# A change to a kernel

A Trainium2 kernel in raw Bass. Each change is traced through the code before it is run; then its result is given, and at the end why.

## The inputs

From the reference program:

~~~python
D_MODEL = 1024
BATCH = 1
SEQ = 256
DEPTH = 2
CHUNK = 128
A_GROUPS = 4
A_GROUP_DIM = 128
A_WIDTH = A_GROUPS * A_GROUP_DIM
B_HEADS = 4
B_HEAD_DIM = 128
B_WIDTH = B_HEADS * B_HEAD_DIM
B_ROT = B_HEAD_DIM // 4
IDX_HEADS = 4
IDX_DIM = 64
IDX_ROT = IDX_DIM // 4
TOPK_MAX = 256
Q_BLOCK = 128
C_WIDTH = 512
CONV_WIDTH = 3
N_BRANCH = 3
D_IN = 2 * A_WIDTH + 3 * B_WIDTH + IDX_HEADS * IDX_DIM + IDX_DIM + IDX_HEADS + 3 * C_WIDTH + N_BRANCH * D_MODEL
N_GROUPS = 4
EXP_PER_GROUP = 8
N_EXPERTS = N_GROUPS * EXP_PER_GROUP
TOP_K_EXP = 2
D_FF_EXPERT = 512
MOE_BLOCK = 128
ROPE_THETA = 500000.0
EPS = 1e-6
NEG = -1e30
kernel_name = "hybrid_gmlp_dsa_shortconv_hiermoe"
_drawn_inputs = setup_inputs
def setup_inputs(seed: int = 0) -> dict:
    key = jax.random.key(seed)
    ks = jax.random.split(key, 20)
    f32 = jnp.float32
    nrm = lambda k, shape, scale: jax.random.normal(k, shape, f32) * scale
    return {
        "x": nrm(ks[0], (BATCH, SEQ, D_MODEL), 1.0),
        "positions": jnp.broadcast_to(jnp.arange(SEQ, dtype=jnp.int32), (BATCH, SEQ)),
        "norm_mix_g": 1.0 + nrm(ks[1], (DEPTH, D_MODEL), 0.02),
        "norm_ffn_g": 1.0 + nrm(ks[2], (DEPTH, D_MODEL), 0.02),
        "norm_final_g": 1.0 + nrm(ks[3], (D_MODEL,), 0.02),
        "w_in": nrm(ks[4], (DEPTH, D_MODEL, D_IN), D_MODEL ** -0.5),
        "gmlp_ws": nrm(ks[5], (DEPTH, A_GROUPS, CHUNK, CHUNK), CHUNK ** -0.5),
        "gmlp_b": 1.0 + nrm(ks[6], (DEPTH, A_GROUPS, CHUNK), 0.02),
        "conv_w": nrm(ks[7], (DEPTH, CONV_WIDTH, C_WIDTH), CONV_WIDTH ** -0.5),
        "w_proj_a": nrm(ks[8], (DEPTH, A_WIDTH, D_MODEL), A_WIDTH ** -0.5),
        "w_proj_b": nrm(ks[9], (DEPTH, B_WIDTH, D_MODEL), B_WIDTH ** -0.5),
        "w_proj_c": nrm(ks[10], (DEPTH, C_WIDTH, D_MODEL), C_WIDTH ** -0.5),
        "w_out": nrm(ks[11], (DEPTH, D_MODEL, D_MODEL), D_MODEL ** -0.5),
        "router_group_w": nrm(ks[12], (DEPTH, D_MODEL, N_GROUPS), D_MODEL ** -0.5),
        "router_group_b": nrm(ks[13], (DEPTH, N_GROUPS), 0.01),
        "router_expert_w": nrm(ks[14], (DEPTH, D_MODEL, N_EXPERTS), D_MODEL ** -0.5),
        "router_expert_b": nrm(ks[15], (DEPTH, N_EXPERTS), 0.01),
        "expert_w_gate": nrm(ks[16], (DEPTH, N_EXPERTS, D_MODEL, D_FF_EXPERT), D_MODEL ** -0.5),
        "expert_w_up": nrm(ks[17], (DEPTH, N_EXPERTS, D_MODEL, D_FF_EXPERT), D_MODEL ** -0.5),
        "expert_w_down": nrm(ks[18], (DEPTH, N_EXPERTS, D_FF_EXPERT, D_MODEL), D_FF_EXPERT ** -0.5),
    }
def setup_inputs(seed=0):
    import zlib
    import numpy as np
    out = dict(_drawn_inputs(seed))
    spreads = {}
    factors = {'norm_final_g': 3.0, 'gmlp_b': 3.575, 'router_group_b': 6.879, 'router_expert_b': 5.078}
    for name, (base, spread) in spreads.items():
        noise = np.random.default_rng([zlib.crc32(name.encode()), seed]).standard_normal(out[name].shape)
        drawn = base * np.exp(spread * noise) if base else spread * noise
        out[name] = __import__('jax').numpy.asarray(drawn.astype(out[name].dtype))
    for name, factor in factors.items():
        out[name] = (out[name] * factor).astype(out[name].dtype)
    return out
~~~

## The kernel

This version passes the check below. Parts that the changes do not touch are left out, as marked.

~~~python
from contextlib import ExitStack
import numpy as np
import concourse.bass as bass
from concourse import mybir
P = 128
ALU = mybir.AluOpType
ACT = mybir.ActivationFunctionType
AX = mybir.AxisListType
F32 = mybir.dt.float32
F32R = mybir.dt.float32r
I32 = mybir.dt.int32
U32 = mybir.dt.uint32
# ... lines 13 to 21 left out
def build_trunk(nc, x_in, positions, norm_mix_g, norm_ffn_g, norm_final_g, w_in, gmlp_ws, gmlp_b, conv_w,
                w_proj_a, w_proj_b, w_proj_c, w_out, router_group_w, router_group_b,
                router_expert_w, router_expert_b, expert_w_gate, expert_w_up, expert_w_down, out):
    _, S, D = x_in.shape
    DEPTH, _, D_IN = w_in.shape
    NT = S // P
    KC = D // P
    HEADS, HD = 4, P
# ... lines 30 to 34 left out
    CONV = conv_w.shape[1]
    NG = router_group_w.shape[2]
    NE = router_expert_w.shape[2]
    EPG = NE // NG
    FF = expert_w_gate.shape[3]
    FC = FF // P
# ... lines 41 to 51 left out
    N_ROUTE = NG + NE
# ... lines 53 to 63 left out
    G_QI, G_Q, G_K, G_V, G_VA, G_U, G_CX, G_CC, G_CB = range(9)
# ... lines 65 to 69 left out
    def out_of(half):
        return "out", half
    STEPS = list(range(9))
    for half in range(2):
        STEPS += [gate_of(b, half) for b in BRANCHES] + [proj_of(b, half) for b in BRANCHES]
    STEPS += [out_of(0), out_of(1)]
    RESULT = {step: n for n, step in enumerate(STEPS)}
    N_RESULTS = len(STEPS)
# ... lines 78 to 90 left out
    RAW0, RAWS = 12, 6
# ... lines 92 to 112 left out
    with ExitStack() as ctx:
        place = {}
        def sb(name, shape, dt=F32):
            place[name] = -(-nc.sbuf_base // 32) * 32, shape
            return ctx.enter_context(nc.sbuf_tensor(name, shape, dt))
# ... lines 118 to 122 left out
        def sem(name):
            return ctx.enter_context(nc.semaphore(name))
        psA, psB, psC, psD = psum("psA"), psum("psB"), psum("psC"), psum("psD")
# ... lines 126 to 130 left out
        xn = sb("xn", [P, NT * D])
        hT = sb("hT", [P, KC, S])
# ... lines 133 to 194 left out
        gfin = hT[:, :, :].rearrange("p c s -> p (c s)")[:, 0:D]
        ident = sb("ident", [P, P])
        before = sb("before", [P, P])
        ones = sb("ones", [P, P])
        before_r = sb("before_r", [P, P], F32R)
        ones_r = sb("ones_r", [P, P], F32R)
        causal = sb("causal", [P, S])
# ... lines 202 to 209 stand in the diff
        g_ffn = sb("g_ffn", [P, KC])
        rg_all = sb("rg_all", [P, DEPTH, KC, NG])
        re_all = sb("re_all", [P, DEPTH, KC, NE])
        rgb_all = sb("rgb_all", [P, DEPTH, NG])
        reb_all = sb("reb_all", [P, DEPTH, NE])
        r_w = sb("r_w", [P, KC, N_ROUTE])
        r_b = sb("r_b", [P, N_ROUTE])
# ... lines 217 to 248 left out
        def part(n):
# ... lines 250 to 276 left out
        staged = [sem(f"staged{s}") for s in range(RAWS)]
        x_landed = sem("x_landed")
        pos_landed = sem("pos_landed")
        rows_landed = sem("rows_landed")
        router_landed = sem("router_landed")
# ... lines 282 to 290 left out
        hT_ps = sem("hT_ps")
# ... lines 292 to 297 left out
        logit_ps = sem("logit_ps")
        pT_ps = sem("pT_ps")
# ... lines 300 to 305 stand in the diff
        selT_ps = sem("selT_ps")
        hidT_ps = sem("hidT_ps")
# ... lines 308 to 310 left out
        xn_act = sem("xn_act")
        hT_act = sem("hT_act")
# ... lines 313 to 320 left out
        kT_act = sem("kT_act")
        exp_act = sem("exp_act")
# ... lines 323 to 328 stand in the diff
        silu_act = sem("silu_act")
        hidT_act = sem("hidT_act")
# ... lines 331 to 336 left out
        layer_params = sem("layer_params")
        inv_dve = sem("inv_dve")
        rstd_dve = sem("rstd_dve")
        xn_dve = sem("xn_dve")
        hT_dve = sem("hT_dve")
# ... lines 342 to 344 left out
        dve_out = sem("dve_out")
# ... lines 346 to 350 left out
        probs = sem("probs")
        v_normed = sem("v_normed")
# ... lines 353 to 358 stand in the diff
        over_known = sem("over_known")
        sel_ready = sem("sel_ready")
# ... lines 361 to 366 left out
        on_act = [n for n, step in enumerate(STEPS) if n <= G_U or is_gate(step)]
        on_dve = [n for n in range(N_RESULTS) if n not in on_act]
# ... lines 369 to 371 left out
        def wait_used(eng, l, i):
            if i in HALF_USES:
                eng.wait_ge(half_used, l * len(HALF_USES) + HALF_USES.index(i) + 1)
            else:
                eng.wait_ge(mixed, l * N_RESULTS + RESULT[USES[i][0]] + 1)
# ... lines 377 to 384 left out
        def sync_program(sp):
            with nc.allow_non_contiguous_dma(reason="256 positions"):
                sp.dma_start(pos_i[:, :], positions.rearrange("a (t p) -> p (a t)", p=P)).then_inc(pos_landed, 16)
# ... lines 388 to 394 stand in the diff
                def load(src, s, words, done_sem):
                    dst = slot(s, words)
                    if len(src.shape) == 3:
                        dst = dst.rearrange("p (c n) -> p c n", c=src.shape[1])
                    sp.dma_start(dst, src).then_inc(done_sem, 16)
                def load_mix(i):
                    if i >= RAWS:
                        wait_used(sp, l, i - RAWS)
                    elif l:
                        sp.wait_ge(pair_freed, ((l - 1) * MAIN_PAIRS + LAST - 1) * STAGES
# ... lines 405 to 416 left out
                    src = w.rearrange("l (c p) n -> l p c n", p=P)[l:l + 1, :, 4 * half:4 * half + 4, col:col + n]
                    load(src.rearrange("l p c n -> p (l c) n"), raw_slot(i), 4 * n, staged[raw_slot(i) - RAW0])
                def load_part(p, experts, s):
                    k, j = p // QB, p % QB
                    e = experts[j]
                    if k < 4:
                        w = (expert_w_gate, expert_w_up)[k % 2]
                        src = w.rearrange("l e (p c) n -> (l e) p (c n)", c=KC)[
                            bass.ds(e, 1), :, SLOT * (k // 2):SLOT * (k // 2 + 1)]
                    else:
                        src = expert_w_down.rearrange("l e (p c) n -> (l e) p (c n)", c=FC)[
                            bass.ds(e, 1), :, SLOT * (k - 4):SLOT * (k - 3)]
                    load(src.rearrange("e p n -> (e p) n"), s, SLOT, landed[s])
# ... lines 430 to 432 left out
                def load_ahead(s):
                    if l:
                        sp.wait_ge(pair_freed, done * STAGES)
# ... lines 436 to 441 stand in the diff
                        sp.dma_start(ws_raw[:, :, :], gmlp_ws.rearrange("l g t s -> l t g s")[
                            l:l + 1].rearrange("l t g s -> t (l g) s")).then_inc(ws_landed, 16)
                        sp.dma_start(bs_all[:, :], gmlp_b.rearrange("l g t -> l (g t)")[
                            l:l + 1].to_broadcast([P, WB])).then_inc(ws_landed, 16)
                    if USES[i] in ((G_CC, 0), (G_CB, 0)):
                        load_ahead((G_CC, G_CB).index(USES[i][0]))
                    if USES[i][1] == 0 and USES[i][0] in [gate_of(b, 1) for b in BRANCHES]:
                        if USES[i][0][1] == BRANCHES[0]:
                            sp.wait_ge(yaT_done, l + 1)
                            sp.wait_ge(pT_ps, l * 2 + 2)
                            sp.wait_ge(dve_out, l * len(on_dve) + 1 + on_dve.index(G_CB))
                        load_ahead(EARLY_AT + BRANCHES.index(USES[i][0][1]))
                def load_raw(i):
                    wait_used(sp, l, i)
                    load_main(raw_slot(i))
                def load_high(i):
                    wait_used(sp, l, i)
                    load_main(high_slot(i))
                load_raw(MIX_SLOTS - 6)
                sp.wait_ge(merged_done, l * 2 + 2)
# ... lines 462 to 464 left out
                sp.wait_ge(merged_ps, l * 2 + 2)
# ... lines 466 to 469 left out
                for n in range(SLOTS, MAIN_SLOTS):
                    i, p = (n - SLOTS) // PAIR_SLOTS, (n - SLOTS) % PAIR_SLOTS
                    if p % QB == 0:
                        sp.wait_ge(pair_freed, (done + i) * STAGES + p // QB + 1)
                        alone(sp)
                    load_main(n)
                sp.wait_ge(pairs_known, l + 2)
                sp.wait_ge(over_known, l + 1)
                alone(sp)
                over_next = sp.value_load(pairs_i[0:1, bass.ds(l + 1, 1)], min_val=0, max_val=(l + 1) * OVER_BLOCKS // QB)
                end = over_next + (l + 1) * MAIN_PAIRS
                with sp.If(over_next > over):
                    with sp.Fori(0, nc.s_assert_within(over_next - over, 0, OVER_BLOCKS // QB)) as i:
                        experts = [sp.value_load(over_i[0:1, bass.ds(i * QB + j, 1)], min_val=0, max_val=NE - 1)
                                   for j in range(QB)]
                        for p in range(PAIR_SLOTS):
                            if p % QB == 0:
# ... lines 487 to 508 stand in the diff
            gp.memset(ident[:, :], 0.0).then_inc(zeroed, 1)
            gp.memset(before[:, :], 0.0).then_inc(zeroed, 1)
# ... lines 511 to 528 left out
            for l in range(DEPTH):
                pool.wait_ge(wsT_act, l + 1)
                alone(pool)
                gp.affine_select(out=wsT[:, :, :], in_=wsT[:, :, :], compare_op=ALU.is_ge, fill=0.0, base=0,
# ... lines 533 to 539 stand in the diff
            def sqrt_table():
                sc.activation(spare[:, :], ones[:, 0:1], ACT.Sqrt)
            for l in range(DEPTH):
                over = over_next if l else 0
                start = over + l * MAIN_PAIRS
                def even_bank(ps, b, dst, gain):
                    for c in range(2):
                        ins = sc.activation(dst[:, 2 * b + c, :], ps[:, b % 2, c * S:(c + 1) * S], ACT.Copy,
                                            scale=gain[:, 2 * b + c:2 * b + c + 1])
                    ins.then_inc(hT_act, 1)
                def mixing_norm():
# ... lines 551 to 553 left out
                    sc.activation(xn[:, 0:D], x[:, 0, :], ACT.Square, accum_out=ss[:, 0:1]).then_inc(ss_act, 1)
                    root_of(0)
                    high(unit_slots(0)[0])
                    act.wait_ge(rstd_dve, l * 2 + 1)
                    sc.activation(xn[:, 0:D], x[:, 0, :], ACT.Copy, scale=rstd[:, 0:1]).then_inc(xn_act, 1)
# ... lines 559 to 576 stand in the diff
                                            x[:, t, :].rearrange("p (q c) -> p c q", c=KC), ACT.Copy, scale=rstd[:, t:t + 1])
                    ins.then_inc(xn_act, 1)
                def high(*uses):
                    for i in uses:
# ... lines 581 to 583 left out
                        sc.activation(high_and_low(i)[0], mix_slot(i), ACT.Copy).then_inc(high_act, 1)
# ... lines 585 to 587 left out
                def merged_part(half):
                    act.wait_ge(merged_ps, l * 2 + half + 1)
                    sc.activation(merged_high[:, 4 * half:4 * half + 4, :].rearrange("p (b c) s -> p b (c s)", b=2),
                                  (psC, psD)[half][:, :, :], ACT.Copy).then_inc(merged_act, 1)
                def result(n):
                    act.wait_ge(mixed, l * N_RESULTS + n + 1)
                    return (psA, psB)[n % 2]
                mixing_norm()
                high(*unit_slots(1))
                ps = result(G_QI)
                sc.activation(idx[:, :, 0:320], ps[:, :, 0:320], ACT.Copy)
                sc.activation(idx[:, :, 384:388], ps[:, :, 320:324], ACT.Copy).then_inc(act_out, 1)
                high(*unit_slots(2))
                sc.activation(q_tok, result(G_Q)[:, :, :], ACT.Copy).then_inc(act_out, 1)
                act.wait_ge(idxT_ps, l + 1)
                sc.activation(qiT[:, :, :], psC[:, 0, :].rearrange("p (a s) -> p a s", a=2), ACT.Copy)
                sc.activation(kiT[:, :], psC[:, 1, 0:S], ACT.Copy).then_inc(idxT_act, 1)
                high(*unit_slots(3))
                sc.activation(k_tok, result(G_K)[:, :, :], ACT.Copy).then_inc(act_out, 1)
# ... lines 607 to 616 left out
                sc.activation(v_tok, result(G_V)[:, :, :], ACT.Copy).then_inc(act_out, 1)
                high(*unit_slots(5))
                act.wait_ge(qT_ps, l + 1)
                sc.activation(qT.rearrange("p (b h) s -> p b (h s)", b=2), psD[:, :, :], ACT.Copy).then_inc(qT_act, 1)
                sc.activation(vg[:, :, :], result(G_VA)[:, :, :], ACT.Gelu_apprx_tanh).then_inc(act_out, 1)
                high(*unit_slots(6))
                act.wait_ge(kT_ps, l + 1)
                sc.activation(kT.rearrange("p (b h) s -> p b (h s)", b=2), psC[:, :, :], ACT.Copy).then_inc(kT_act, 1)
# ... lines 625 to 638 left out
                sc.activation(pT[:, 1:3, :, :].rearrange("p k h q -> p k (h q)"), psC[:, :, :], ACT.Copy).then_inc(pT_act, 1)
                high(*unit_slots(10))
                act.wait_ge(ybT_ps, l + 1)
                sc.activation(ybT[:, :, :].rearrange("p (b h) s -> p b (h s)", b=2), psD[:, :, :], ACT.Copy).then_inc(ybT_act, 1)
                act.wait_ge(wsT_ps, l + 1)
                sc.activation(wsT[:, :, :].rearrange("p h s -> p (h s)"), psC[:, 0, :], ACT.Copy).then_inc(wsT_act, 1)
                act.wait_ge(dve_out, l * len(on_dve) + 1 + on_dve.index(G_CB))
                sc.activation(branch_high[2][:, :, :], ycT[:, :, :], ACT.Copy).then_inc(branch_act, 1)
# ... lines 647 to 669 left out
                def pair(g):
# ... lines 671 to 680 left out
                    sc.activation(hidT.rearrange("p c n -> p (c n)"), psD[:, 0, :], ACT.Copy).then_inc(hidT_act, 1)
                    act.wait_ge(pair_freed, g * STAGES + STAGES)
                    for n in range(2):
                        sc.activation(y_high[:, n, :], psC[:, n, :], ACT.Copy).then_inc(y_act, 1)
# ... lines 685 to 694 left out
            sc.activation(xn[:, 0:D], x[:, 0, :], ACT.Square, accum_out=ss[:, 0:1]).then_inc(ss_act, 1)
            act.wait_ge(inv_dve, 3 * DEPTH + 1)
            sc.activation(rstd[:, :], inv[:, :], ACT.Sqrt).then_inc(root, 1)
        def vector_program(dve):
# ... lines 699 to 727 left out
            v.tensor_copy(cols[:, :], psD[:, 1, 0:cols.shape[1]]).then_inc(setup_done, 1)
# ... lines 729 to 738 left out
            for l in range(DEPTH):
# ... lines 740 to 749 left out
                        high_part, low_part = high_and_low(i)
                        v.tensor_tensor(low_part, mix_slot(i), high_part, ALU.subtract).then_inc(low_dve, 1)
# ... lines 752 to 761 stand in the diff
                    link(v.tensor_tensor_reduce(xn[:, D:2 * D], x[:, 1, :], x[:, 1, :], 1.0, 0.0, ALU.mult, ALU.add, ss[:, 1:2]))
                    dve.wait_ge(ss_act, l * 2 + which + 1)
                    variance(ss[:, :], 1.0 / D, link)
                def mixing_norm():
# ... lines 766 to 768 left out
                    v.tensor_scalar(xn[:, D:2 * D], x[:, 1, :], rstd[:, 1:2], None, ALU.mult).then_inc(xn_dve, 1)
                    parameters()
# ... lines 771 to 777 stand in the diff
                                                         g_mix[:, m:m + 1], hT_high[:, m, :], ALU.mult, ALU.subtract)
                        ins.then_inc(hT_dve, 1)
# ... lines 780 to 789 stand in the diff
                    dve.wait_ge(mixed, l * N_RESULTS + n + 1)
                    return (psA, psB)[n % 2]
                dve.wait_ge(x_landed, 16 * NT)
                mixing_norm()
                def rope(view, cos_t, sin_t, heads, half):
# ... lines 795 to 797 left out
                    cb = cos_t.unsqueeze(2).to_broadcast([P, NT, heads, half])
# ... lines 799 to 805 left out
                dve.wait_ge(act_out, l * len(on_act) + 1 + on_act.index(G_QI))
# ... lines 807 to 812 left out
                dve.wait_ge(act_out, l * len(on_act) + 1 + on_act.index(G_Q))
                rope(q_tok.rearrange("p t (h w) -> p t h w", h=HEADS), cos[:, :, :], sin[:, :, :], HEADS, ROT).then_inc(q_roped, 1)
                low(*unit_slots(3))
                dve.wait_ge(act_out, l * len(on_act) + 1 + on_act.index(G_K))
# ... lines 817 to 833 left out
                dve.wait_ge(act_out, l * len(on_act) + 1 + on_act.index(G_VA))
# ... lines 835 to 842 left out
                for b, pr, nk in ((0, p0, P), (1, rel, S)):
                    dve.wait_ge(logit_ps, l * 2 + b + 1)
                    if b == 0:
                        src = psD[:, 0, :].rearrange("p (h s) -> p h s", h=HEADS)
                        link(v.scalar_tensor_tensor(pr[:, :, 0:nk], src, LOGIT_SCALE,
                                                    maskb[:, b:b + 1, 0:nk].to_broadcast([P, HEADS, nk]), ALU.mult, ALU.add))
                    else:
                        for r in range(2):
                            src = psC[:, r, :].rearrange("p (h s) -> p h s", h=2)
# ... lines 852 to 859 left out
                v.tensor_copy(zz, result(G_CX)[:, :, :].rearrange("p b (m s) -> p b m s", m=2)).then_inc(dve_out, 1)
                dve.wait_ge(dve_out, l * len(on_dve) + 1 + on_dve.index(G_CX))
# ... lines 862 to 871 left out
                ps = result(G_CC)
                v.tensor_tensor(zz, ps[:, :, :].rearrange("p b (m s) -> p b m s", m=2), zz, ALU.mult).then_inc(dve_out, 1)
                dve.wait_ge(dve_out, l * len(on_dve) + 1 + on_dve.index(G_CC))
# ... lines 875 to 884 left out
                ps = result(G_CB)
                v.tensor_tensor(ycT[:, :, :].rearrange("p (b m) s -> p b (m s)", b=2), ps[:, :, :],
                                tmp[:, :].rearrange("p (b n) -> p b n", b=2), ALU.mult).then_inc(dve_out, 1)
# ... lines 888 to 897 left out
                dve.wait_ge(act_out, l * len(on_act) + 1 + on_act.index(G_U))
# ... lines 899 to 917 left out
                for half in range(2):
                    dst = merged[:, :, 512 * half:512 * half + 512]
                    t2 = tmp[:, :].rearrange("p (b n) -> p b n", b=2)
                    for i, branch in enumerate(BRANCHES):
                        n = RESULT[proj_of(branch, half)]
                        gate = gates[:, branch].rearrange("p (b h) s -> p b (h s)", b=2)
                        dve.wait_ge(act_out, l * len(on_act) + 1 + on_act.index(RESULT[gate_of(branch, half)]))
                        v.tensor_tensor(dst if i == 0 else t2, result(n)[:, :, :], gate, ALU.mult).then_inc(dve_out, 1)
                        dve.wait_ge(dve_out, l * len(on_dve) + 1 + on_dve.index(n))
# ... lines 927 to 940 left out
                low(*unit_slots(19))
                merged_part(1)
# ... lines 943 to 957 stand in the diff
                    ins = v.max(gtop[:, t, :], glog[:, t, :])
                link(ins, True)
# ... lines 960 to 962 left out
                v.tensor_tensor(ex[:, :, 0:NG], glog[:, :, 0:NG], gtop[:, :, 0:1].to_broadcast([P, NT, NG]), ALU.subtract)
                link(v.tensor_copy(gidx[:, :], gtop_i[:, :, 0]))
                for t in range(NT):
                    ins = v.tensor_scalar(gpen[:, t, :], iota[:, 0:NG], gidx[:, t:t + 1], NEG, ALU.not_equal, ALU.mult)
# ... lines 967 to 976 left out
                v.tensor_tensor(ex[:, :, NG:NG + 1], etop[:, :, 1:2], etop[:, :, 0:1], ALU.subtract).then_inc(route_args, 1)
# ... lines 978 to 982 left out
                v.tensor_tensor(member[:, :, :], oh0[:, :, :], oh1[:, :, :], ALU.add).then_inc(members, 1)
# ... lines 984 to 996 left out
                def choose_weights(i):
                    blk = i * QB
                    v.tensor_copy(ident_w[:, P:].rearrange("p (t h j) -> p t h j", t=NT, h=2),
                                  wt_parts[:, :, :, bass.ds(blk, QB)]).then_inc(pair_w_ready, 1)
# ... lines 1001 to 1009 left out
                def gathered(g):
                    for b in range(2):
                        dve.wait_ge(gather_ps, g * 2 + b + 1)
                        v.tensor_tensor(xT[:, 4 * b:4 * b + 4, :], psA[:, b, :].rearrange("p (c n) -> p c n", c=4),
                                              g_ffn[:, 4 * b:4 * b + 4].unsqueeze(2).to_broadcast([P, 4, P]), ALU.mult).then_inc(xT_done, 1)
                def add_rows(g, last=False):
                    for t in range(NT):
                        dve.wait_ge(scatter_ps[t], g + 1)
                        v.tensor_tensor(x[:, t, :].rearrange("p (b n) -> p b n", b=2), x[:, t, :].rearrange("p (b n) -> p b n", b=2),
                                        (psB if last and t else psA)[:, :, :], ALU.add).then_inc(x_added, 1)
# ... lines 1020 to 1023 left out
                def pair_rest(g, gather_next, beside_down=None):
                    dve.wait_ge(pair_freed, g * STAGES + 4)
                    dve.wait_ge(silu_act, g + 1)
                    v.scalar_tensor_tensor(hid, silu, slot_w, psB[:, 1, :], ALU.mult, ALU.mult).then_inc(hid_done, 1)
# ... lines 1028 to 1031 left out
                    for n in range(2):
                        dve.wait_ge(y_act, g * 2 + n + 1)
                        v.tensor_tensor(y_low[:, n, :], psC[:, n, :], y_high[:, n, :], ALU.subtract).then_inc(y_dve, 1)
                def pair_count():
# ... lines 1036 to 1043 left out
                    v.tensor_copy(pairs_i[:, bass.ds(l + 1, 1)], pairs_f[:, :]).then_inc(pairs_known, 1)
                def overflow_experts():
                    src, dst = cumA, cumB
                    for s in (1, 2, 4, 8, 16):
                        link(v.tensor_tensor(dst[:, 16:], src[:, 16:], src[:, 16 - s:16 + NE - s], ALU.add))
                        src, dst = dst, src
# ... lines 1050 to 1093 left out
            last(v.tensor_tensor_reduce(xn[:, D:2 * D], x[:, 1, :], x[:, 1, :], 1.0, 0.0, ALU.mult, ALU.add, ss[:, 1:2]))
            dve.wait_ge(ss_act, 2 * DEPTH + 1)
            variance(ss[:, :], 1.0 / D, last)
            last(newton_step(3 * DEPTH + 1, last))
            dve.wait_ge(gfin_landed, 16)
            for t in range(NT):
                v.scalar_tensor_tensor(xn[:, t * D:(t + 1) * D], x[:, t, :], rstd[:, t:t + 1], gfin[:, :],
                                       ALU.mult, ALU.mult).then_inc(final_done, 1)
# ... lines 1102 to 1108 stand in the diff
            for l in range(DEPTH):
                over = over_next if l else 0
                done = over + l * MAIN_PAIRS
# ... lines 1112 to 1115 left out
                def product(o, xs, ws, weights_stationary, start, stop):
                    for i, (a, b) in enumerate(TERMS):
# ... lines 1118 to 1120 left out
                def free_result(n):
                    if n < 2:
                        return
                    if n - 2 in on_act:
                        pe.wait_ge(act_out, l * len(on_act) + 1 + on_act.index(n - 2))
                    else:
                        pe.wait_ge(dve_out, l * len(on_dve) + 1 + on_dve.index(n - 2))
# ... lines 1128 to 1145 stand in the diff
                    n = N_IDX if step == G_QI else WB
                    ps = (psA, psB)[RESULT[step] % 2]
                    free_result(RESULT[step])
                    if token_major(step):
                        for i in range(2):
                            w = split(USE[step, i])
# ... lines 1152 to 1158 stand in the diff
                            ins.then_inc((half_used, mixed)[i], 1)
                        return
                    w = [split(USE[step, i]) for i in range(2)]
                    for m in range(4):
                        for c in range(KC):
                            ins = product(ps[:, m // 2, (m % 2) * S:(m % 2 + 1) * S], [h[:, c, :] for h in (hT_high, hT_low)],
                                          [wp[:, c % 4, m * P:(m + 1) * P] for wp in w[c // 4]], True, c == 0, c == KC - 1)
# ... lines 1166 to 1182 left out
                def head_transposes(src, ps, ready, freed, done_sem):
# ... lines 1184 to 1218 left out
                def spatial_transposes():
                    pe.wait_ge(ws_landed, l * 32 + 32)
                    for h in range(HEADS):
                        ins = te.transpose(psC[:, 0, h * P:(h + 1) * P], ws_raw[:, h, :], ident[:, :])
                    ins.then_inc(wsT_ps, 1)
                def spatial():
                    pe.wait_ge(tri_done, l + 1)
                    pe.wait_ge(v_normed, l + 1)
                    for h in range(HEADS):
                        for t in range(NT):
# ... lines 1229 to 1235 stand in the diff
                group(G_K)
                index_scores()
                group(G_V)
                head_transposes(q_tok, psD, q_roped, lambda: pe.wait_ge(rel_act, l * 2 + 1), qT_ps)
                group(G_VA)
                head_transposes(k_tok, psC, k_roped, lambda: pe.wait_ge(rel_act, l * 2 + 2), kT_ps)
# ... lines 1242 to 1261 left out
                def project(branch, half):
                    pe.wait_ge(branch_low_dve, l * 3 + BRANCHES.index(branch) + 1)
# ... lines 1264 to 1280 left out
                for part in range(2):
                    for half in range(2):
                        n = RESULT[out_of(half)]
                        w = split(USE[out_of(half), part])
                        if part == 0:
                            free_result(n)
                        if half == 0:
                            pe.wait_ge(merged_low_dve, l * 2 + part + 1)
                        for t in range(NT):
                            for c in range(4):
                                m = 4 * part + c
# ... lines 1292 to 1319 stand in the diff
                    if s in OVER_SLOTS:
                        count = count + over
                    pe.wait_ge(landed[s], count * 16)
                    return s
                def gather(b):
                    for c in range(4 * b, 4 * b + 4):
                        for t in range(NT):
                            o = t * D + c * P
# ... lines 1328 to 1348 left out
                def scatter(g, t, last=False):
                    ps = psB if last and t else psA
# ... lines 1351 to 1388 left out
                pe.wait_ge(xn_act, l * 2 + 2)
# ... lines 1390 to 1439 left out
~~~

## The check

Each version is built for the chip and then run in the instruction-level simulator with its race detector on. The run must end, and the outputs must be finite and agree with the reference within bounds. A version can fail by a data race, a semaphore race, a deadlock, NaN or inf, wrong values, a read of memory that it has not written, or a refusal by the build. The simulator fills memory that was never written with NaN and refuses most reads of bytes that still belong to an earlier tile.

## Change 1, to the kernel above

~~~diff
--- before.py
+++ after.py
@@ -202,8 +202,9 @@
         iota = sb("iota", [P, NE])
         slots1 = sb("slots1", [P, BLK])
         thresholds = sb("thresholds", [P, S // BLK - 1])
-        rows = sb("rows", [DEPTH * (KC + CONV * 4), P])
-        cols = sb("cols", [P, DEPTH * (KC + CONV * 4)])
+        FFN_COLS = DEPTH * (KC + CONV * 4)
+        rows = sb("rows", [FFN_COLS + DEPTH * KC, P])
+        cols = sb("cols", [P, FFN_COLS + DEPTH * KC])
         g_mix = sb("g_mix", [P, KC])
         w_conv = sb("w_conv", [P, CONV * 4])
         g_ffn_all = sb("g_ffn_all", [P, DEPTH, KC])
@@ -300,6 +301,8 @@
         ybT_ps = sem("ybT_ps")
         wsT_ps = sem("wsT_ps")
         vm_ps = sem("vm_ps")
+        out_ps = sem("out_ps")
+        routeT_ps = sem("routeT_ps")
         route_ps = sem("route_ps")
         rank_ps = sem("rank_ps")
         gather_ps = sem("gather_ps")
@@ -323,6 +326,7 @@
         pT_act = sem("pT_act")
         ybT_act = sem("ybT_act")
         wsT_act = sem("wsT_act")
+        routeT_act = sem("routeT_act")
         route_exp = sem("route_exp")
         trig_act = sem("trig_act")
         selT_act = sem("selT_act")
@@ -353,6 +357,8 @@
         yaT_done = sem("yaT_done")
         ycT_done = sem("ycT_done")
         merged_done = sem("merged_done")
+        x_mixed = sem("x_mixed")
+        routeT_dve = sem("routeT_dve")
         route_args = sem("route_args")
         members = sem("members")
         pairs_known = sem("pairs_known")
@@ -388,7 +394,8 @@
             for t in range(NT):
                 sp.dma_start(x[:, t, :], x_in[0, t * P:(t + 1) * P, :]).then_inc(x_landed, 16)
             sp.dma_start(rows[0:DEPTH * KC, :], norm_mix_g.rearrange("l (c p) -> (l c) p", p=P)).then_inc(rows_landed, 16)
-            sp.dma_start(rows[DEPTH * KC:, :], conv_w.rearrange("l k (c p) -> (l k c) p", p=P)).then_inc(rows_landed, 16)
+            sp.dma_start(rows[DEPTH * KC:FFN_COLS, :], conv_w.rearrange("l k (c p) -> (l k c) p", p=P)).then_inc(rows_landed, 16)
+            sp.dma_start(rows[FFN_COLS:, :], norm_ffn_g.rearrange("l (c p) -> (l c) p", p=P)).then_inc(rows_landed, 16)
             for l in range(DEPTH):
                 over = over_next if l else 0
                 done = over + l * MAIN_PAIRS
@@ -436,6 +443,8 @@
                     load_main(s)
                 for i in range(MIX_SLOTS):
                     load_mix(i)
+                    if l == 0 and i == RAWS - 1:
+                        router_loads(sp)
                     if USES[i] == (G_K, 0) and l:
                         sp.wait_ge(pair_freed, done * STAGES)
                     if USES[i] == (G_CX, 0):
@@ -487,22 +496,21 @@
                                 sp.wait_ge(pair_freed, (done + LAST + i) * STAGES + p // QB + 1)
                                 alone(sp)
                             load_part(p, [l * NE + e for e in experts], OVER_SLOTS[p])
-            sp.wait_ge(route_ps, DEPTH)
+            sp.wait_ge(route_ps, DEPTH * NT)
             sp.dma_start(gfin, norm_final_g.rearrange("(a d) -> a d", a=1).to_broadcast([P, D])).then_inc(gfin_landed, 16)
             for t in range(NT):
                 sp.wait_ge(final_done, t + 1)
                 sp.dma_start(out[0, t * P:(t + 1) * P, :], xn[:, t * D:(t + 1) * D]).then_inc(out_stored, 16)
             sp.wait_ge(out_stored, 16 * NT)
-        def router_loads(act):
+        def router_loads(sp):
             with nc.allow_non_contiguous_dma(reason="a few gains"):
-                act.dma_start(g_ffn_all[:, :, :], norm_ffn_g.rearrange("l (p c) -> p l c", c=KC)).then_inc(router_landed, 16)
-                act.dma_start(rg_all[:, :, :, :].rearrange("p l c n -> p l (c n)"),
-                              router_group_w.rearrange("l (p c) n -> p l (c n)", c=KC)).then_inc(router_landed, 16)
-                act.dma_start(re_all[:, :, :, :].rearrange("p l c n -> p l (c n)"),
-                              router_expert_w.rearrange("l (p c) n -> p l (c n)", c=KC)).then_inc(router_landed, 16)
-                act.dma_start(rgb_all[:, :, :].rearrange("p l n -> p (l n)"),
+                sp.dma_start(g_ffn_all[:, :, :], norm_ffn_g.rearrange("l (p c) -> p l c", c=KC)).then_inc(router_landed, 16)
+                for l in range(DEPTH):
+                    sp.dma_start(rg_all[:, l], router_group_w.rearrange("l (c p) n -> l p c n", p=P)[l]).then_inc(router_landed, 16)
+                    sp.dma_start(re_all[:, l], router_expert_w.rearrange("l (c p) n -> l p c n", p=P)[l]).then_inc(router_landed, 16)
+                sp.dma_start(rgb_all[:, :, :].rearrange("p l n -> p (l n)"),
                               router_group_b.rearrange("(a l) n -> a (l n)", a=1).to_broadcast([P, DEPTH * NG])).then_inc(router_landed, 16)
-                act.dma_start(reb_all[:, :, :].rearrange("p l n -> p (l n)"),
+                sp.dma_start(reb_all[:, :, :].rearrange("p l n -> p (l n)"),
                               router_expert_b.rearrange("(a l) n -> a (l n)", a=1).to_broadcast([P, DEPTH * NE])).then_inc(router_landed, 16)
         def pool_program(pool):
             gp = nc.gpsimd
@@ -533,7 +541,6 @@
                                  pattern=[[0, HEADS], [1, P]], channel_multiplier=-1).then_inc(tri_done, 1)
         def scalar_program(act):
             sc = nc.scalar
-            router_loads(act)
             act.wait_ge(setup_link, TRIG_READY)
             sc.activation(sin[:, :, :], ang[:, 0], ACT.Sin)
             sc.activation(cos[:, :, :], ang[:, 1], ACT.Sin).then_inc(trig_act, 1)
@@ -559,18 +566,23 @@
                     high(unit_slots(0)[1])
                     act.wait_ge(layer_cols, l + 1)
                     for b in range(4):
-                        act.wait_ge(hT_ps, l * 8 + b + 1)
+                        act.wait_ge(hT_ps, l * 4 + b + 1)
                         even_bank((psA, psB)[b // 2], b, hT_high, g_mix)
                 def router_norm():
+                    def turned(bank, c, n, t):
+                        sc.activation(hT[:, c:c + n, t * P:(t + 1) * P],
+                                      bank[:, 0:n * P].rearrange("p (c s) -> p c s", c=n), ACT.Copy).then_inc(routeT_act, 1)
                     sqrt_table()
-                    act.wait_ge(dve_out, (l + 1) * len(on_dve))
+                    for t in range(NT):
+                        act.wait_ge(routeT_ps, l * 5 + t + 1)
+                        turned(psC[:, t, :], 0, 4, t)
+                    act.wait_ge(x_mixed, l * 2 + 2)
                     sc.activation(xn[:, 0:D], x[:, 0, :], ACT.Square, accum_out=ss[:, 0:1]).then_inc(ss_act, 1)
-                    act.wait_ge(layer_params, l + 1)
-                    act.wait_ge(hT_ps, l * 8 + 5)
-                    even_bank(psA, 0, hT, g_ffn)
+                    act.wait_ge(routeT_ps, l * 5 + 3)
+                    turned(psD[:, 0, :], 4, 4, 0)
+                    act.wait_ge(routeT_ps, l * 5 + 4)
+                    turned(psD[:, 1, :], 4, 2, 1)
                     root_of(2)
-                    act.wait_ge(hT_ps, l * 8 + 7)
-                    even_bank(psB, 2, hT, g_ffn)
                     act.wait_ge(rstd_dve, l * 2 + 2)
                     for t in range(NT):
                         ins = sc.activation(xn[:, t * D:(t + 1) * D].rearrange("p (c q) -> p c q", c=KC),
@@ -752,10 +764,11 @@
                 def parameters():
                     v.tensor_copy(g_mix[:, :], cols[:, bass.ds(l * KC, KC)]).then_inc(layer_cols, 1)
                     v.tensor_copy(w_conv[:, :], cols[:, bass.ds(l * (4 * CONV) + DEPTH * KC, 4 * CONV)])
-                    dve.wait_ge(router_landed, 16 * 5)
+                    dve.wait_ge(router_landed, 16 * (3 + 2 * DEPTH))
                     v.tensor_copy(g_ffn[:, :], g_ffn_all[:, bass.ds(l, 1), :].rearrange("p l c -> p (l c)"))
-                    v.tensor_copy(r_w[:, :, 0:NG], rg_all[:, bass.ds(l, 1), :, :].rearrange("p l c n -> p (l c) n"))
-                    v.tensor_copy(r_w[:, :, NG:], re_all[:, bass.ds(l, 1), :, :].rearrange("p l c n -> p (l c) n"))
+                    gain = cols[:, FFN_COLS + l * KC:FFN_COLS + (l + 1) * KC].unsqueeze(2)
+                    v.tensor_tensor(r_w[:, :, 0:NG], rg_all[:, l], gain.to_broadcast([P, KC, NG]), ALU.mult)
+                    v.tensor_tensor(r_w[:, :, NG:], re_all[:, l], gain.to_broadcast([P, KC, NE]), ALU.mult)
                     v.tensor_copy(r_b[:, 0:NG], rgb_all[:, bass.ds(l, 1), :].rearrange("p l n -> p (l n)"))
                     v.tensor_copy(r_b[:, NG:], reb_all[:, bass.ds(l, 1), :].rearrange("p l n -> p (l n)")).then_inc(layer_params, 1)
                 def squares(which):
@@ -771,7 +784,7 @@
                     dve.wait_ge(layer_params, l + 1)
                     low(*unit_slots(0))
                     for b in range(4):
-                        dve.wait_ge(hT_act, l * 6 + b + 1)
+                        dve.wait_ge(hT_act, l * 4 + b + 1)
                         for c in range(2):
                             m = 2 * b + c
                             ins = v.scalar_tensor_tensor(hT_low[:, m, :], (psA, psB)[b // 2][:, b % 2, c * S:(c + 1) * S],
@@ -780,10 +793,8 @@
                     low(*unit_slots(1))
                 def router_norm():
                     squares(1)
-                    for b, ps in ((1, psA), (3, psB)):
-                        dve.wait_ge(hT_ps, l * 8 + 5 + b)
-                        v.tensor_tensor(hT[:, 2 * b:2 * b + 2, :], ps[:, 1, :].rearrange("p (c s) -> p c s", c=2),
-                                        g_ffn[:, 2 * b:2 * b + 2].unsqueeze(2).to_broadcast([P, 2, S]), ALU.mult).then_inc(hT_dve, 1)
+                    dve.wait_ge(routeT_ps, l * 5 + 5)
+                    v.tensor_copy(hT[:, 6:8, P:S], psC[:, 0, 0:2 * P].rearrange("p (c s) -> p c s", c=2)).then_inc(routeT_dve, 1)
                     newton_step(l * 3 + 3, link).then_inc(rstd_dve, 1)
                     dve.wait_ge(rstd_dve, l * 2 + 2)
                 def result(n):
@@ -943,15 +954,16 @@
                 for half in range(2):
                     n = RESULT[out_of(half)]
                     dst = x[:, :, 512 * half:512 * half + 512]
-                    v.tensor_tensor(dst, dst, result(n)[:, :, :], ALU.add).then_inc(dve_out, 1)
+                    dve.wait_ge(out_ps, l * 2 + half + 1)
+                    v.tensor_tensor(dst[:, 0, :], dst[:, 0, :], (psA, psB)[n % 2][:, 0, :], ALU.add).then_inc(x_mixed, 1)
+                    v.tensor_tensor(dst[:, 1, :], dst[:, 1, :], result(n)[:, 1, :], ALU.add).then_inc(dve_out, 1)
                 dve.wait_ge(dve_out, (l + 1) * len(on_dve))
                 router_norm()
-                dve.wait_ge(route_ps, l + 1)
-                lg = psC[:, :, 0:N_ROUTE]
+                lg = psB[:, :, 0:N_ROUTE]
                 for t in range(NT):
+                    dve.wait_ge(route_ps, l * 2 + t + 1)
                     v.scalar_tensor_tensor(elog[:, t].rearrange("p g e -> p (g e)"), lg[:, t, NG:], rstd[:, t:t + 1],
                                            r_b[:, NG:], ALU.mult, ALU.add)
-                for t in range(NT):
                     ins = v.scalar_tensor_tensor(glog[:, t, 0:NG], lg[:, t, 0:NG], rstd[:, t:t + 1], r_b[:, 0:NG], ALU.mult, ALU.add)
                 link(ins, True)
                 for t in range(NT):
@@ -1102,7 +1114,7 @@
         def tensor_program(pe):
             te = nc.tensor
             pe.wait_ge(consts, 3)
-            pe.wait_ge(rows_landed, 32)
+            pe.wait_ge(rows_landed, 48)
             n_rows = rows.shape[0]
             te.transpose(psD[:, 1, 0:n_rows], rows[:, :], ident[0:n_rows, 0:n_rows]).then_inc(cols_ps, 1)
             pe.wait_ge(setup_done, 1)
@@ -1128,18 +1140,24 @@
                 def spin(n):
                     for _ in range(n):
                         te.matmul(psD[:, 1, 0:P], ones[:, :], before[:, :], start=True, stop=True)
-                def norm_transposes(which):
-                    if which == 0:
-                        pe.wait_ge(xn_act, l * 2 + 1)
-                        pe.wait_ge(xn_dve, l + 1)
-                    else:
-                        pe.wait_ge(dve_out, (l + 1) * len(on_dve))
+                def route_transposes(bank, cs, t):
+                    for k, c in enumerate(cs):
+                        ins = te.transpose(bank[:, k * P:(k + 1) * P], x[:, t, c * P:(c + 1) * P], ident[:, :])
+                    ins.then_inc(routeT_ps, 1)
+                def route(half, t):
+                    for c in range(4 * half, 4 * half + 4):
+                        ins = te.matmul(psB[:, t, 0:N_ROUTE], hT[:, c, t * P:(t + 1) * P], r_w[:, c, :],
+                                        start=c == 0, stop=c == KC - 1)
+                    return ins
+                def norm_transposes():
+                    pe.wait_ge(xn_act, l * 2 + 1)
+                    pe.wait_ge(xn_dve, l + 1)
                     for b in range(4):
                         ps = (psA, psB)[b // 2]
                         for c in range(2):
                             m = 2 * b + c
                             for t in range(NT):
-                                src = xn[:, t * D + m * P:t * D + (m + 1) * P] if which == 0 else x[:, t, m::KC]
+                                src = xn[:, t * D + m * P:t * D + (m + 1) * P]
                                 ins = te.transpose(ps[:, b % 2, c * S + t * P:c * S + t * P + P], src, ident[:, :])
                         ins.then_inc(hT_ps, 1)
                 def group(step):
@@ -1152,7 +1170,7 @@
                             for c in range(4):
                                 k = 4 * i + c
                                 if step == G_QI and k in (0, 4, 6):
-                                    pe.wait_ge(hT_dve, l * 6 + max(k // 2, 1) + 1)
+                                    pe.wait_ge(hT_dve, l * 4 + max(k // 2, 1) + 1)
                                 for t in range(NT):
                                     ins = product(ps[:, t, 0:n], [h[:, k, t * P:(t + 1) * P] for h in (hT_high, hT_low)],
                                                   [wp[:, c, :] for wp in w], False, k == 0, k == KC - 1)
@@ -1229,7 +1247,7 @@
                             o = psC[:, h // 2, (h % 2) * S + t * P:(h % 2) * S + (t + 1) * P]
                             ins = te.matmul(o, vg[:, t, h * HD:(h + 1) * HD], wsT[:, h, :], start=True, stop=True)
                     ins.then_inc(vm_ps, 1)
-                norm_transposes(0)
+                norm_transposes()
                 group(G_QI)
                 group(G_Q)
                 index_transposes()
@@ -1292,28 +1310,39 @@
                                 o = slice(t * P, (t + 1) * P)
                                 ins = product((psA, psB)[n % 2][:, t, :], [merged_high[:, m, o], merged_low[part][:, c, o]],
                                               [wp[:, c, :] for wp in w], False, m == 0, m == KC - 1)
+                            if part == 1 and t == 0:
+                                ins.then_inc(out_ps, 1)
+                                if half == 1:
+                                    pe.wait_ge(dve_out, l * len(on_dve) + 1 + on_dve.index(RESULT[out_of(0)]))
+                                    for u in range(NT):
+                                        route_transposes(psC[:, u, :], range(4), u)
                         if part == 0:
                             ins.then_inc(half_used, 1)
                         if part == 0 and half == 0:
                             merged_transposes(1)
                         if part == 1:
                             ins.then_inc(mixed, 1)
-                norm_transposes(1)
-                for c in range(KC):
-                    if c % 4 == 0:
-                        pe.wait_ge(hT_act, l * 6 + 4 + c // 4 + 1)
-                    if c % 4 == 2:
-                        pe.wait_ge(hT_dve, l * 6 + 4 + c // 4 + 1)
-                    for t in range(NT):
-                        ins = te.matmul(psC[:, t, 0:N_ROUTE], hT[:, c, t * P:(t + 1) * P], r_w[:, c, :],
-                                        start=c == 0, stop=c == KC - 1)
-                ins.then_inc(route_ps, 1)
-                spin(14)
+                pe.wait_ge(x_mixed, l * 2 + 2)
+                route_transposes(psD[:, 0, :], range(4, 8), 0)
+                pe.wait_ge(layer_params, l + 1)
+                for t in range(NT):
+                    pe.wait_ge(routeT_act, l * 4 + t + 1)
+                    route(0, t)
+                pe.wait_ge(dve_out, (l + 1) * len(on_dve))
+                route_transposes(psD[:, 1, :], (4, 5), 1)
+                route_transposes(psC[:, 0, :], (6, 7), 1)
+                pe.wait_ge(routeT_act, l * 4 + 3)
+                route(1, 0).then_inc(route_ps, 1)
+                pe.wait_ge(routeT_act, l * 4 + 4)
+                pe.wait_ge(routeT_dve, l + 1)
+                route(1, 1).then_inc(route_ps, 1)
+                spin(15)
                 pe.wait_ge(members, l + 1)
                 for o, w, t, start, stop in ((0, before_r, 0, True, True), (1, ones_r, 0, True, False), (1, before_r, 1, False, True),
                                              (2, ones_r, 0, True, False), (2, ones_r, 1, False, True)):
                     ins = te.matmul(psD[:, 0, o * NE:(o + 1) * NE], w[:, :], member[:, t, :], start=start, stop=stop)
                 ins.then_inc(rank_ps, 1)
+                spin(4)
                 def expert_arrived(i, p, tail):
                     s = OVER_SLOTS[p] if tail else pair_slot(i, p)
                     count = l * LOADS[s] + (LOADS[s] + i if tail else (i * PAIR_SLOTS + p) // SLOTS + 1)
~~~

### Trace

1. The hunks in order.
- `rows`, `cols` grow by `DEPTH * KC`; `FFN_COLS` is new.
- New semaphores `out_ps`, `routeT_ps`, `routeT_act`, `x_mixed`, `routeT_dve`.
- SP: a third `rows` DMA; `router_loads(sp)` at l = 0, i = 5; `gfin` waits `route_ps >= DEPTH * NT`.
- `router_loads`: moved from ACT to SP, router weights per layer in `(c p)` layout.
- ACT: `hT_ps` stride 8 to 4; `router_norm` copies psC and psD banks into `hT`, and waits on `x_mixed` instead of `dve_out`.
- DVE: `router_landed` count, `r_w` scaled by `gain`, `hT_act` stride 4, a copy into `hT[:, 6:8, P:S]`, residual add split by t, logits read from psB.
- PE: `rows_landed` 48, `route_transposes`, `route`, `hT_dve` stride 4, increment of `out_ps`, `spin(15)`, `spin(4)`.

2. Shapes. FFN_COLS = 2·(8+12) = 40; `rows` has 56 partitions, and the transpose writes 56 fp32 columns of psD bank 1. Three DMAs give 48, the full count PE waits for. `router_landed`: 1 + 4 + 2 = 7 DMAs = 112 = 16·(3+4). Growth is 64 bytes per partition in `cols`.

3. Can the moved loads block? SP issues uses 0..5 without waits at l = 0, then `router_loads`, before `wait_used` for i = 6. DVE's wait in `parameters()` is therefore met.

4. Values. `hT[p, c, s]` = x[s, c·128+p]; `rg_all[p, l, c]` is row c·128+p; `cols[p, 40+8l+c]` = norm_ffn_g[l, c·128+p], written by the setup copy of all `cols.shape[1]` columns. All three layouts agree. `g_ffn` keeps `(p c)` for `gathered`. Every new DVE operand has at most one PSUM input, and PSUM writes are fp32.

5. Counts per layer.
- `hT_ps` 4, `hT_act` 4, `hT_dve` 4, matching the new strides.
- `out_ps` 2, `x_mixed` 2, `route_ps` 2 (final 4 = DEPTH·NT).
- `routeT_ps` 5, in PE order: psC0, psC1, psD0, psD1, psC0 again. ACT waits for +1..+4, DVE for +5.
- `routeT_act` 4, `routeT_dve` 1. Each has one incrementing engine.

6. Deadlock? PE after (part 1, half 1, t 0) waits `dve_out` for out_of(0); that needs `mixed` for n = 21, raised at the end of (part 1, half 0), earlier in PE's stream. DVE half 1 waits `out_ps >= 2`, raised before that PE wait. `x_mixed >= 2` follows. ACT's `turned` calls need only `routeT_ps`; `root_of(2)` comes after all four, and DVE's `squares(1)` needs `ss_act`, raised after `x_mixed`. No cycle appears.

7. Residual add. RESULT[out_of(0)] = 21 (psB), out_of(1) = 22 (psA). DVE reads bank `[:, 0, :]` after `out_ps`, while PE writes `[:, 1, :]`, a different bank. The t = 1 add goes through `result(n)`, waiting on `mixed`. Does the first transpose of `x[:, 0, 0:512]` follow the t = 0 add, although PE waits on the t = 1 add's `dve_out`? Both sit in order on DVE's strict FIFO, and the later one's completion increment is awaited, which orders it.

8. ACT's Square reads all of `x[:, 0, :]` after `x_mixed >= l*2+2`, the second t = 0 add. It no longer follows the half 1 t = 1 add, which writes only `x[:, 1]`. It writes `xn[:, 0:D]`; whether `merged` or `tmp` alias `xn` lies in left-out lines.

9. psC and psD banks.
- First transposes into psC0 and psC1: earlier readers are ACT's `merged_part(0)`; PE waited `merged_low_dve` at part 0. psD after `merged_low_dve` at part 1 likewise. The DVE side of that chain (lines 927 to 942) is partly left out.
- Second write of psC0 (`(6, 7), 1`): ACT's read of psC0 raises `routeT_act` +1, and PE waited for it in the loop before `route(0, 0)`. Closed by that wait.
- `spin(15)` writes psD1 after `routeT_act >= l*4+4`, ACT's read of psD1.
- Rank matmuls write psD0 after `routeT_act >= l*4+3`.
- `spin(4)` writes psD bank 1 after `rank_ps`, while the rank result is read from bank 0. Later readers of psD bank 1 in the expert phase are not printed.
- DVE reads psC0 while ACT may read psD1: separate banks.

10. psB as the logit target. `route(0, 0)` writes psB0, last read by the half 0 adds; PE waited on `dve_out` for out_of(0), covering both psB banks. Two groups are open, each in its own bank, so `start=c == 0` of t = 1 does not clear t = 0's bits. The Trainium skill's page "PSUM — Partial Sum Buffer" confines the zero region to the bank holding the output, so the interleaved transposes into psD1 and psC0 leave psB's bits alone. DVE reads psB0 after `route_ps` +1 while PE writes psB1; it reads psB1 after +2.

11. `hT` coverage for `route`. t = 0: c 0..3 (act +1), c 4..7 (act +3). t = 1: c 0..3 (act +2), c 4..5 (act +4), c 6..7 (`routeT_dve`). Every slice is written and awaited before its matmul. `r_w` is awaited through `layer_params`, now by PE directly. At l = 1, `r_w` is rewritten after DVE has passed `route_ps` +2 of layer 0.

12. Earlier users of `hT` bytes. Could ACT's earlier `turned` overwrite `hT_high`/`hT_low` if they alias `hT`? The last PE readers of `hT_high`'s bytes are the out steps, which read them as `merged_high`: chunks 0..3 in part 0, before the first `route_transposes`, and chunks 4..7 in part 1, before the transposes into `psD[:, 0, :]`; for each chunk `turned` waits on a later PE instruction through `routeT_ps`, and matmuls complete in program order. `gfin` overwrites `hT` after `route_ps >= 4`, the last reader.

13. Removed waits. ACT loses `layer_params` and the full `dve_out` wait. It no longer reads `g_ffn` here. Its later read of `x[:, 1]` follows `rstd_dve >= l*2+2`, which DVE raises after the adds. Later writes to `x` in `add_rows` follow the routing, hence the transposes. DVE reads `rstd` after its own `rstd_dve` wait. The new `cols` read on DVE stands beside the existing `g_mix` read of `cols`. `ss[:, 0:1]` is rewritten by ACT after `x_mixed`, long after the mixing `variance`.

14. Build. The `(c p)` router loads have runs of 4 and 32 elements, 1024 descriptors each, under `allow_non_contiguous_dma`, far below the 65,535 limit of the Trainium skill's page "DMA: Bandwidth & Descriptors". In `for u in range(NT)` and `route` no name used later by the out loop is clobbered: `ins` and `c` inside the helpers are local, and the t = 1 pass resets `ins` before `mixed`.

15. Weighing. The printed lines give matching counts, no wait cycle and an ordering wait for each new bank reuse. The riskiest new access is the second transpose into `psC[:, 0, :]`, closed by `pe.wait_ge(routeT_act, l * 4 + t + 1)`. Remaining doubt lies in aliases of `xn` and in `spin(4)`'s bank, both in left-out lines. The forecast is a pass, with a data race the likeliest alternative.

Verdict before the run: it passes the check (chance of passing: 70 in 100).

### Result

The version passed the check. It also gave the right result on a Trainium2 chip.

## Why change 1 passed

A near version failed with a data race:

~~~text
PsumBankConflict: PSUM bank conflict (core 0): Activation READ(psD) and the earlier DVE READ(psD) both use PSUM bank 7, partitions 0-31, and nothing orders them: the earlier instruction is DVE instruction #212 and engine Activation is only synchronized with DVE instructions through #207.
Prior Instruction I-2998 : DVE TensorCopy wait:S[routeT_ps]>=3 out=[dt.float32@hT_set+1664:[[2048, 128], [256, 2], [1, 128]]] in=[dt.float32@psD_set+768:[[1024, 128], [1, 256]]]  update:S[routeT_dve]++1
[cut]
~~~

From that version to this one (the hunks that bear on the fault; 2 others are left out):

~~~diff
--- before.py
+++ after.py
@@ -570,18 +570,17 @@
                         even_bank((psA, psB)[b // 2], b, hT_high, g_mix)
                 def router_norm():
-                    def turned(ps, c, n, t):
-                        return sc.activation(hT[:, c:c + n, t * P:(t + 1) * P],
-                                             ps[:, t, 0:n * P].rearrange("p (c s) -> p c s", c=n), ACT.Copy)
+                    def turned(bank, c, n, t):
+                        sc.activation(hT[:, c:c + n, t * P:(t + 1) * P],
+                                      bank[:, 0:n * P].rearrange("p (c s) -> p c s", c=n), ACT.Copy).then_inc(routeT_act, 1)
                     sqrt_table()
-                    act.wait_ge(routeT_ps, l * 3 + 1)
                     for t in range(NT):
-                        ins = turned(psC, 0, 4, t)
-                    ins.then_inc(routeT_act, 1)
+                        act.wait_ge(routeT_ps, l * 5 + t + 1)
+                        turned(psC[:, t, :], 0, 4, t)
                     act.wait_ge(x_mixed, l * 2 + 2)
                     sc.activation(xn[:, 0:D], x[:, 0, :], ACT.Square, accum_out=ss[:, 0:1]).then_inc(ss_act, 1)
-                    act.wait_ge(routeT_ps, l * 3 + 2)
-                    turned(psD, 4, 4, 0).then_inc(routeT_act, 1)
-                    act.wait_ge(routeT_ps, l * 3 + 3)
-                    turned(psD, 4, 2, 1).then_inc(routeT_act, 1)
+                    act.wait_ge(routeT_ps, l * 5 + 3)
+                    turned(psD[:, 0, :], 4, 4, 0)
+                    act.wait_ge(routeT_ps, l * 5 + 4)
+                    turned(psD[:, 1, :], 4, 2, 1)
                     root_of(2)
                     act.wait_ge(rstd_dve, l * 2 + 2)
@@ -795,6 +794,6 @@
                 def router_norm():
                     squares(1)
-                    dve.wait_ge(routeT_ps, l * 3 + 3)
-                    v.tensor_copy(hT[:, 6:8, P:S], psD[:, 1, 2 * P:4 * P].rearrange("p (c s) -> p c s", c=2)).then_inc(routeT_dve, 1)
+                    dve.wait_ge(routeT_ps, l * 5 + 5)
+                    v.tensor_copy(hT[:, 6:8, P:S], psC[:, 0, 0:2 * P].rearrange("p (c s) -> p c s", c=2)).then_inc(routeT_dve, 1)
                     newton_step(l * 3 + 3, link).then_inc(rstd_dve, 1)
                     dve.wait_ge(rstd_dve, l * 2 + 2)
@@ -1326,14 +1324,15 @@
                             ins.then_inc(mixed, 1)
                 pe.wait_ge(x_mixed, l * 2 + 2)
-                route_transposes(psD, 1, (0,))
+                route_transposes(psD[:, 0, :], range(4, 8), 0)
                 pe.wait_ge(layer_params, l + 1)
-                pe.wait_ge(routeT_act, l * 3 + 1)
                 for t in range(NT):
+                    pe.wait_ge(routeT_act, l * 4 + t + 1)
                     route(0, t)
                 pe.wait_ge(dve_out, (l + 1) * len(on_dve))
-                route_transposes(psD, 1, (1,))
-                pe.wait_ge(routeT_act, l * 3 + 2)
+                route_transposes(psD[:, 1, :], (4, 5), 1)
+                route_transposes(psC[:, 0, :], (6, 7), 1)
+                pe.wait_ge(routeT_act, l * 4 + 3)
                 route(1, 0).then_inc(route_ps, 1)
-                pe.wait_ge(routeT_act, l * 3 + 3)
+                pe.wait_ge(routeT_act, l * 4 + 4)
                 pe.wait_ge(routeT_dve, l + 1)
                 route(1, 1).then_inc(route_ps, 1)
~~~

The weakest place is the split of the last token tile's chunks 4..7 between ACT and DVE. The Trainium skill, page "PSUM — Partial Sum Buffer", states the deciding rule: two engines may not use one bank × quadrant at once, two readers included, even on disjoint columns.

The near version put all four chunks in `psD[:, 1]`. ACT's `turned(psD, 4, 2, 1)` read columns 0 to 255, DVE's copy read `psD[:, 1, 2 * P:4 * P]`, and both waited only on `routeT_ps >= l * 3 + 3`. The message names the DVE copy, I-2998 (`psD_set+768` = 512 + 256, `routeT_ps>=3`), in bank 7; the ACT side is cut, and is likely that `turned`. Message and page agree.

This version splits the chunks: `route_transposes(psD[:, 1, :], (4, 5), 1)` for ACT, `route_transposes(psC[:, 0, :], (6, 7), 1)` for DVE, which reads `psC[:, 0, 0:2 * P]`. ACT's read of `psD[:, 1]` also stands here; it is safe because DVE's copy has left that bank. Reusing `psC[:, 0]` is ordered by `pe.wait_ge(routeT_act, l * 4 + t + 1)` at t = 0: ACT's read completes before PE rewrites the bank, and DVE's wait for `l * 5 + 5` follows that rewrite. Dropping that wait: not run.

The trace in hindsight. The forecast was right. Step 9 decided it: it closed the rewrite of `psC[:, 0]` by the `routeT_act` wait and noted that DVE and ACT read separate banks, the point the near version broke, though in one line, without stating the reader-against-reader rule. Steps 8, 9 and 12 rested on left-out lines: aliases of `xn` and `hT`, the `merged_low_dve` chain, later users of `spin(4)`'s bank. Step 3 took `RAWS` uses as wait-free with part of `load_mix` left out. The detector reported no race at these places in the run; one right chip result does not prove their ordering.

To carry over. When the evacuation of a PSUM result is split between ScalarE and VectorE, check that the two read different banks (or quadrants) or are ordered, since disjoint columns of one bank still collide. If the split reuses a bank, find the wait on its earlier reader before PE rewrites it.
